# A change to a kernel

A Trainium2 kernel in raw Bass. Each change is traced through the code before it is run; then its result is given, and at the end why.

## The inputs

From the reference program:

~~~python
D_MODEL = 1024
BATCH = 1
SEQ = 256
DEPTH = 1
PLE_DIM = 256
D_CONF = D_MODEL // 2
D_SC = D_MODEL // 2
N_GROUPS_CONF = 8
N_GROUPS_SC = 8
CONF_KERNEL = 31
SC_KERNEL = 3
FFN_KERNEL = 3
D_FF = 2816
EPS = 1e-6
W_IN_COLS = 2 * D_CONF + 3 * D_SC + 2 * D_MODEL
HEAD_DIM = 64
SWA_Q_HEADS = 8
SWA_KV_HEADS = 2
SWA_GROUP = SWA_Q_HEADS // SWA_KV_HEADS
WINDOW = 128
DIFF_HEADS = 4
DIFF_V_DIM = 2 * HEAD_DIM
SWA_WIDTH = SWA_Q_HEADS * HEAD_DIM
DIFF_WIDTH = DIFF_HEADS * DIFF_V_DIM
MIX_WIDTH = SWA_WIDTH + DIFF_WIDTH
QA_COLS = SWA_Q_HEADS * HEAD_DIM
KA_COLS = SWA_KV_HEADS * HEAD_DIM
VA_COLS = SWA_KV_HEADS * HEAD_DIM
QB_COLS = DIFF_HEADS * 2 * HEAD_DIM
KB_COLS = DIFF_HEADS * 2 * HEAD_DIM
VB_COLS = DIFF_HEADS * DIFF_V_DIM
IN_COLS = QA_COLS + KA_COLS + VA_COLS + QB_COLS + KB_COLS + VB_COLS
Q_BLOCK = 128
D_FF_2 = 4 * D_MODEL
CONV_WIDTH = 3
_drawn_inputs = setup_inputs
def setup_inputs(seed=0):
    out = dict(first_inputs(seed))
    for name, value in second_inputs(seed + 1).items():
        if name != "x":
            out[name + "_2"] = value
    return out
def setup_inputs(seed=0):
    import zlib
    import numpy as np
    out = dict(_drawn_inputs(seed))
    spreads = {}
    factors = {'b_gate': 8.0,
     'ln_a_b': 4.768,
     'conv_f_b': 4.076,
     'g_ple': 5.335,
     'diff_lq1_2': 6.161,
     'diff_lk1_2': 5.218,
     'conv_b_2': 3.421,
     'diff_lq2_2': 64.0,
     'diff_lk2_2': 64.0}
    for name, (base, spread) in spreads.items():
        noise = np.random.default_rng([zlib.crc32(name.encode()), seed]).standard_normal(out[name].shape)
        drawn = base * np.exp(spread * noise) if base else spread * noise
        out[name] = __import__('jax').numpy.asarray(drawn.astype(out[name].dtype))
    for name, factor in factors.items():
        out[name] = (out[name] * factor).astype(out[name].dtype)
    return out
~~~

## The kernel

This version passes the check below. Parts that the changes do not touch are left out, as marked.

~~~python
import math
from contextlib import ExitStack
import numpy as np
import concourse.bass as bass
from concourse import mybir
P = 128
TOK = 256
D = 1024
DC = D // P
D_CONF = D_SC = 512
CK = D_CONF // P
TAPS_A, TAPS_B, TAPS_F = 31, 3, 3
# ... lines 13 to 17 left out
HD = 64
# ... lines 19 to 22 left out
PHASES = [
    ("in", 36, 8), ("b_out", 4, 8), ("ple", 4, 4), ("a_out", 4, 8), ("o", 8, 8),
    ("up", 2 * FC, 8), ("down", 16, 11), ("gate", 8, 8),
    ("in2", 18, 8), ("out2", 8, 8), ("up2", 2 * FC2, 8), ("down2", 32, 8),
]
UNIT0, BLOCKS, UNITS = {}, {}, {}
_n = 0
for _name, _units, _blocks in PHASES:
    UNIT0[_name], BLOCKS[_name], UNITS[_name] = _n, _blocks, _units
    _n += _units
N_UNITS = _n
RING = 4
LEAD = 3
def unit_blocks(u):
    for name, units, blocks in PHASES:
        if UNIT0[name] <= u < UNIT0[name] + units:
# ... lines 39 to 45 stand in the diff
IN2_TILES = [("k_a", 0), ("q_a", 0), ("v_a", 0), ("q_a", 1), ("q_a", 2), ("q_a", 3), ("k_b", 0),
             ("q_b", 0), ("k_b", 1), ("q_b", 1), ("v_b", 0), ("k_b", 2), ("v_b", 1), ("q_b", 2),
             ("k_b", 3), ("v_b", 2), ("q_b", 3), ("v_b", 3)]
COPIED = {tile: n + 1 for n, tile in enumerate(IN2_TILES)}
V_TILES = [tile for tile in IN2_TILES if tile[0][0] == "v"]
LATE_Y = 5
OUT2_BEGUN = 4
def make_steps():
    steps = [dict(unit=u if u < len(IN2_TILES) else None, copies=[], v_trans=None, score=None,
                  trans=None, pv=None, y_sum=None, y_scale=None, y_chunks=[], out2=None)
             for u in range(23)]
    for u, tile in enumerate(IN2_TILES):
        at = max(u, 2)
        steps[at]["copies"].append((tile, u))
        if tile in V_TILES:
            steps[at + 1]["v_trans"] = V_TILES.index(tile)
    for m in range(N_MAPS):
        steps[m + 3]["score"], steps[m + 4]["trans"], steps[m + 5]["pv"] = m, m, m
# ... lines 64 to 70 stand in the diff
            step["out2"] = (n - len(IN2_TILES), there)
        there += len(step["y_chunks"])
    return steps
STEPS = make_steps()
# ... lines 75 to 82 stand in the diff
assert TILE0["in2"] + len(IN2_TILE) == TILE0["out2"]
CHUNK0 = {}
_n = 0
for _name, _chunks in [("h_in", DC), ("s", CK), ("a", CK), ("mix", DC), ("f", FC), ("y", DC), ("f2", FC2)]:
    CHUNK0[_name] = _n
    _n += _chunks
DEFERRED0 = {"in": 0, "up": DC, "gate": 2 * DC, "in2": 3 * DC, "up2": 4 * DC}
IN_DEFERRED = 8
NORMS = ["in", "ln", "up", "gate", "final", "post", "up2", "post2"]
NORM = {name: i for i, name in enumerate(NORMS)}
SQ, ADD = {}, {}
for _name in NORMS:
    for _c in range(CK if _name == "ln" else DC):
# ... lines 96 to 99 left out
SQ_SRC0 = {"up": 0, "gate": DC, "final": 2 * DC, "up2": 3 * DC}
SCALES = {"in": 1, "up": 2, "gate": 3, "final": 4, "up2": 5}
SCALED0 = {"in": 0, "up": IN_DEFERRED, "gate": IN_DEFERRED + 2 * FC,
           "up2": IN_DEFERRED + 2 * FC + DC}
# ... lines 104 to 106 left out
FF_CHUNK0 = {"up": CHUNK0["f"], "up2": CHUNK0["f2"]}
CONV_STEPS = [{5: 1, 6: 2, 7: 3}.get(u, 0) if u < 8 else (2 if u % 3 < 2 else 1) if u < 20 else
              3 if u < 24 else 2 for u in range(36)]
assert sum(CONV_STEPS) >= 2 * TAPS_A
IN_CHUNKS = [[], [0], [1, 2], [3, 4], [5, 6], [7], [], []]
# ... lines 112 to 119 stand in the diff
            ("conv_f_w", FC * TAPS_F), ("conv_f_b", FC), ("g_ple", DC), ("g_final", DC),
            ("attn_pre_g_2", DC), ("swa_out_g_2", 4), ("diff_subln_g_2", 1), ("attn_post_g_2", DC),
            ("ffn_pre_g_2", DC), ("conv_w_2", 2 * FC2 * TAPS_F), ("conv_b_2", 2 * FC2),
# ... lines 123 to 142 left out
def tile_release():
    r = {}
    for i in range(CK):
# ... lines 146 to 149 left out
        r[TILE0["ple"] + i] = ("branch_ready", i + 1)
        r[TILE0["a_out"] + i] = ("mix_step", 4 + i + 1)
    for n in range(2 * DC):
        r[20 + n] = ("gates_ready", n + 1)
    for c in range(DC):
        r[TILE0["o"] + c] = ("sq_src", SQ_SRC0["up"] + c + 1)
        r[TILE0["down"] + c] = ("sq_src", SQ_SRC0["gate"] + c + 1)
        r[TILE0["gate"] + c] = ("pg_ready", c + 1)
        r[TILE0["out2"] + c] = ("branch_ready", 4 + c + 1)
        r[TILE0["down2"] + c] = ("branch_ready", 4 + DC + c + 1)
    for j in range(FC):
        r[TILE0["up"] + 2 * j] = ("taps_done", 2 * j + 2)
        r[TILE0["up"] + 2 * j + 1] = ("src_ready", CHUNK0["f"] + j + 1)
# ... lines 163 to 169 stand in the diff
def build(nc, d):
    f32, f32r = mybir.dt.float32, mybir.dt.float32r
    ALU, ACT, AX = mybir.AluOpType, mybir.ActivationFunctionType, mybir.AxisListType
    ds = bass.ds
    with ExitStack() as ctx:
        sem = lambda name: ctx.enter_context(nc.semaphore(name))
        at = [(nc.sbuf_base + 63) // 32 * 32]
        def sb(name, shape, dt=f32, offset=None):
            size = 4 * math.prod(shape[1:])
            size = (size + 31) // 32 * 32
            if offset is not None:
                return nc.alloc_sbuf_tensor_at(name, shape, dt, offset=offset)
            t = nc.alloc_sbuf_tensor_at(name, shape, dt, offset=at[0])
# ... lines 183 to 194 left out
        tmp = [sb(f"tmp{i}", [P, TOK]) for i in range(4)]
# ... lines 196 to 213 left out
        ev = [sb(f"ev{i}", [P, TOK]) for i in range(4)]
# ... lines 215 to 229 left out
        conv = place("conv", [P, CK, TOK])
# ... lines 231 to 233 left out
        a_hi, a_lo = place("a_hi", [P, CK, TOK], f32r), place("a_lo", [P, CK, TOK], f32r)
# ... lines 235 to 248 left out
        y_hi, y_lo = place("y_hi", [P, DC, TOK], f32r), place("y_lo", [P, DC, TOK], f32r)
# ... lines 250 to 258 left out
        bank = [ctx.enter_context(nc.psum_tensor(f"bank{i}", [P, 512], f32)) for i in range(8)]
        stat, rbc = bank[4], bank[5]
        a_pad = [bank[6], bank[7], bank[4], bank[5]]
# ... lines 262 to 268 stand in the diff
        g_first_in, ident_in, dist_in = sem("g_first_in"), sem("ident_in"), sem("dist_in")
        vec_in, const_in, p_in = sem("vec_in"), sem("const_in"), sem("p_in")
        raw_in = [sem(f"raw_in{i}") for i in range(RING)]
        hi_ready = sem("hi_ready")
        lo_ready = [sem(f"lo_ready{i}") for i in range(RING)]
        unit_done = sem("unit_done")
        src_ready = sem("src_ready")
        op_hi, op_lo = sem("op_hi"), sem("op_lo")
# ... lines 277 to 294 left out
        sig_ready = sem("sig_ready")
        pad_ready = sem("pad_ready")
        conv_step = sem("conv_step")
# ... lines 298 to 303 stand in the diff
        branch_ready = sem("branch_ready")
        tap_ready = sem("tap_ready")
        taps_done = sem("taps_done")
# ... lines 307 to 325 left out
        yT_done = sem("yT_done")
# ... lines 327 to 332 left out
        def _(sp):
# ... lines 334 to 358 left out
            for name, units, _ in PHASES:
# ... lines 360 to 368 left out
                if name == "gate":
                    sp.wait_ge(unit_done, UNIT0["gate"])
# ... lines 371 to 378 left out
        def _(pool):
            nc.gpsimd.memset(minus_half[:], -0.5).then_inc(pool_const, 1)
            pool.wait_ge(pool_const, 1)
            def rest_of_unit(u, it=0, blocks=None):
                if u < N_UNITS and on_pool(u):
                    s, n = slot(u), (blocks or unit_blocks(u)) * P
                    pool.wait_ge(hi_ready, RING * it + (u + 1))
                    nc.gpsimd.tensor_tensor(w_lo[s][:, 0:n], raw[s][:, 0:n],
                                            w_hi[s][:, 0:n].bitcast(f32), ALU.subtract
                                            ).then_inc(lo_ready[s], 1)
            def add_square(name, c):
                if (name, c) not in ADD:
                    return
                n = ADD[name, c]
                pool.wait_ge(sq_ready, SQ[name, c])
                if c > 1:
                    pool.wait_ge(sum_ready, ADD[name, c - 1])
                total = sumsq[:, 1 if name == "final_g" else 0, :]
                nc.gpsimd.tensor_tensor(total, sq[(n - 1) % 4][:], total, ALU.add
                                        ).then_inc(sum_ready, 1)
            steps = [0]
            def small_step():
                steps[0] += 1
                return pow_step, 1
            def after_small():
                pool.wait_ge(pow_step, steps[0])
# ... lines 405 to 408 left out
            for c in range(DC):
                add_square("in", c)
            power("in")
            for u in range(1, UNIT0["b_out"] + 1):
# ... lines 413 to 422 stand in the diff
                add_square("up", c)
            for j in range(RING):
                rest_of_unit(UNIT0["up"] + j + LEAD)
                if j == 0:
                    power("up")
            with pool.Fori(1, FC // 2, 1) as it:
                for j in range(RING):
                    if UNIT0["up"] + j + LEAD < UNIT0["up"] + RING:
                        rest_of_unit(UNIT0["up"] + j + LEAD, it, 8)
                    else:
                        rest_of_unit(UNIT0["up"] + j + LEAD, it, BLOCKS["down"])
            for c in range(DC):
                rest_of_unit(UNIT0["down"] + 2 * c + LEAD)
                rest_of_unit(UNIT0["down"] + 2 * c + 1 + LEAD)
                if c > 0:
# ... lines 438 to 451 stand in the diff
                                    ).then_inc(*small_step())
            after_small()
            nc.gpsimd.tensor_tensor(rstd_sq[:], rstd[:], rstd[:], ALU.mult
                                    ).then_inc(*small_step())
            after_small()
            nc.gpsimd.tensor_tensor(mean_sq[:, 2:4], rstd_sq[:], mean_sq[:, 2:4], ALU.mult
                                    ).then_inc(*small_step())
            after_small()
            nc.gpsimd.tensor_scalar(mean_sq[:, 2:4], mean_sq[:, 2:4], EPS, None, ALU.add
# ... lines 461 to 468 left out
            for n, step in enumerate(STEPS):
# ... lines 470 to 476 left out
                if 3 <= n < 3 + DC:
                    c = n - 3
                    if c == 0:
                        pool.wait_ge(h_lo_ready, DEFERRED0["in2"] + DC)
                        pool.wait_ge(scales_ready, SCALES["final"])
                        pool.wait_ge(vec_in, 16)
                    nc.gpsimd.tensor_scalar(X[:, c, :], X[:, c, :], vcol("g_final", c), None,
                                            ALU.mult).then_inc(x_final, 1)
# ... lines 485 to 519 left out
        def _(act):
            def round_unit(u, it=0, blocks=None):
                s, n = slot(u), (blocks or unit_blocks(u)) * P
                act.wait_ge(raw_in[s], 16 * it + 16 * (u // RING + 1))
                if u >= RING:
                    act.wait_ge(unit_done, RING * it + (u - RING + 1))
                nc.scalar.activation(w_hi[s][:, 0:n], raw[s][:, 0:n], ACT.Copy).then_inc(hi_ready, 1)
            def ahead(u):
                if u + LEAD < N_UNITS:
                    round_unit(u + LEAD)
            def square(name, c, source, scale=1.0):
# ... lines 531 to 539 left out
                nc.scalar.activation(to, source, ACT.Square, scale=scale).then_inc(sq_ready, 1)
            def gained(name, c, gain):
                nc.scalar.activation((h2_hi if name in ("in", "in2") else h_hi)[:, c, :],
                                     X[:, c, :], ACT.Copy, scale=gain).then_inc(h_hi_ready, 1)
# ... lines 544 to 547 left out
            def keep_scales(name, parts=1):
                act.wait_ge(rbc_ready, NORM[name] + 1)
                nc.scalar.activation(scales[:, 0:parts, :].rearrange("p s t -> p (s t)"),
                                     rbc[:, 0:parts * TOK], ACT.Copy).then_inc(scales_ready, 1)
            def round_chunk(n, hi):
                act.wait_ge(src_ready, n + 1)
                nc.scalar.activation(hi, src[n % 2][:], ACT.Copy).then_inc(op_hi, 1)
# ... lines 555 to 580 left out
            for i in range(CK):
                for r in range(3):
                    u = 8 + 3 * i + r
                    ahead(u)
                    if r == 0:
                        act.wait_ge(unit_done, u + 1)
# ... lines 587 to 592 left out
            for n in range(2 * DC):
                u = 20 + n
                ahead(u)
                if n == 1:
                    round_chunk(CHUNK0["s"] + CK - 1, s_hi[:, CK - 1, :])
                act.wait_ge(unit_done, u + 1)
                g, c, b = (gate_b, n, DC + n) if n < DC else (gate_a, n - DC, n - DC)
                nc.scalar.activation(g[:, c, :], bank[slot(u)][:, 0:TOK], ACT.Sigmoid,
                                     bias=vcol("b_gate", b)).then_inc(gates_ready, 1)
            for i in range(4):
                ahead(UNIT0["b_out"] + i)
                if i == 0:
                    for c in range(CK):
                        act.wait_ge(ln_step, c + 1)
                        square("ln", c, conv[:, c, :])
            def keep_embedding(i):
                act.wait_ge(unit_done, UNIT0["ple"] + i + 1)
# ... lines 610 to 637 stand in the diff
                    round_chunk(CHUNK0["mix"] + c, h2_hi[:, c, :])
            for c in range(DC):
                ahead(UNIT0["o"] + c)
                gained_and_squared("up", "up", c, vcol("g_ffn", c))
            def round_hidden(n0, j, q):
                act.wait_ge(src_ready, j + (n0 + 1))
                nc.scalar.activation(f_hi[:, ds(j, 1), :], src[q][:], ACT.Copy).then_inc(op_hi, 1)
            def gelu(name, j, q, per_pair):
                act.wait_ge(taps_done, 2 * per_pair * j + (TAPS_DONE0[name] + 2))
                nc.scalar.activation(ev[q][:], cg[q][:], ACT.Gelu_apprx_tanh).then_inc(gelu_ready, 1)
            def feed_forward(name, it, value_conv, w, b, first=False, last_blocks=None):
                base, t0, n0 = UNIT0[name], TILE0[name], FF_CHUNK0[name]
                per_pair = 2 if value_conv else 1
                for n in range(RING):
# ... lines 652 to 660 left out
                    if r == 0 or value_conv:
                        act.wait_ge(scaled, RING * it + (SCALED0[name] + n + 1))
                        col = per_pair * j + r
                        nc.scalar.activation((cg if r == 0 else cv)[q][:],
                                             bank[slot(t0 + n)][:, 0:TOK], ACT.Identity,
                                             bias=vcol(b, col), scale=vcol(w, 3 * col + 2)
# ... lines 667 to 674 left out
            for n in range(DC):
# ... lines 676 to 678 left out
                ahead(UNIT0["down"] + 2 * n + 1)
                if n == 0:
                    round_hidden(CHUNK0["f"], FC - 1, 1)
                if n > 0:
                    gained_and_squared("gate", "gate", n - 1, vcol("g_ple", n - 1))
            gained_and_squared("gate", "gate", DC - 1, vcol("g_ple", DC - 1))
            def final_chunk(c):
                gained_and_squared("final", "in2", c, gg[:, c:c + 1])
                square("final_g", c, X[:, c, :], vcol("g_final", c))
            act.wait_ge(gg_ready, 1)
            for c in range(DC):
# ... lines 690 to 705 stand in the diff
                to = v_a[:] if kind == "v_a" else v_b[:, :, P * h:P * (h + 1)]
                nc.scalar.activation(to, bank[slot(IN2_TILE["v_T", i])][:, 0:TOK].rearrange(
                    "p (b n) -> p b n", b=2), ACT.Copy).then_inc(v_ready, 1)
            def exps(m):
# ... lines 710 to 713 left out
                for b, (lo, hi) in enumerate(((0, P), (P, 3 * P))):
                    nc.scalar.activation(prob[m % 2][:, lo:hi], score[m % 2][:, lo:hi], ACT.Exp,
                                         bias=neg_max[:, m, b:b + 1],
                                         accum_out=row_sum[:, m, b:b + 1]).then_inc(exp_done, 1)
                if kind == "swa":
                    nc.scalar.activation(sink_exp[:, m, :], neg_max[:, m, :], ACT.Exp,
                                         bias=sinks[:, h:h + 1]).then_inc(sink_done, 1)
# ... lines 721 to 753 left out
            def keep_branch(name, norm, c, unit, gain):
                act.wait_ge(unit_done, unit + 1)
# ... lines 756 to 782 left out
        def _(dve):
            def rest_of_unit(u, it=0, blocks=None):
                if on_pool(u):
                    return
                s, n = slot(u), (blocks or unit_blocks(u)) * P
                dve.wait_ge(hi_ready, RING * it + (u + 1))
                nc.vector.tensor_tensor(w_lo[s][:, 0:n], raw[s][:, 0:n],
                                        w_hi[s][:, 0:n].bitcast(f32), ALU.subtract
                                        ).then_inc(lo_ready[s], 1)
            def ahead(u):
                if u + LEAD < N_UNITS:
                    rest_of_unit(u + LEAD)
# ... lines 795 to 800 left out
            def mean_square(name):
                dve.wait_ge(stat_ready, NORM[name] + 1)
                if name == "final":
                    nc.vector.tensor_copy(mean_sq[:, 2:4], stat[:, 2:4])
                nc.vector.tensor_scalar(mean_sq[:, 0:2], stat[:, 0:2], EPS, None, ALU.add
                                        ).then_inc(ms_ready, 1)
            def scale_tile(name, n, t, u, it=0):
                dve.wait_ge(unit_done, RING * it + (u + 1))
# ... lines 809 to 811 left out
                nc.vector.tensor_tensor(tile, tile, scales[:, 0, :], ALU.mult).then_inc(scaled, 1)
# ... lines 813 to 815 left out
            def rest_of_chunk(n, hi, lo):
                dve.wait_ge(op_hi, n + 1)
                nc.vector.tensor_tensor(lo, src[n % 2][:], hi.bitcast(f32), ALU.subtract
                                        ).then_inc(op_lo, 1)
# ... lines 820 to 855 left out
            for u in range(IN_DEFERRED):
# ... lines 857 to 862 left out
                for c in IN_CHUNKS[u]:
                    n = CHUNK0["h_in"] + c
                    src_free(n)
                    nc.vector.scalar_tensor_tensor(src[n % 2][:], X[:, c, :], g_first[:, c:c + 1],
                                                   scales[:, 0, :], ALU.mult, ALU.mult
                                                   ).then_inc(src_ready, 1)
# ... lines 869 to 889 left out
            for c in range(2):
                dve.wait_ge(p_hi_ready, c + 1)
                nc.vector.tensor_tensor(p_lo[:, c, :], p_raw[:, c, :], p_hi[:, c, :].bitcast(f32),
                                        ALU.subtract).then_inc(p_lo_ready, 1)
            for i in range(CK):
                for r in range(3):
# ... lines 896 to 899 left out
                    if r == 1:
                        dve.wait_ge(sig_ready, CK + i + 1)
                        dve.wait_ge(unit_done, u + 1)
                        nc.vector.tensor_tensor(cv_pad[:, i, TAPS_B - 1:], bank[slot(u)][:, 0:TOK],
                                                ev[i][:], ALU.mult).then_inc(pad_ready, 1)
                    conv_beside(u)
                    if r == 2:
                        n, sc = CHUNK0["s"] + i, sconv[:, i % 2, :]
                        dve.wait_ge(pad_ready, CK + i + 1)
# ... lines 909 to 911 left out
                        for tap in (0, 1):
                            dve.wait_ge(sconv_step, 3 * i + 1 + tap)
                            nc.vector.scalar_tensor_tensor(sc, cv_pad[:, i, tap:tap + TOK],
                                                           vcol("conv_b_w", 3 * i + tap), sc,
                                                           ALU.mult, ALU.add).then_inc(sconv_step, 1)
                        dve.wait_ge(sconv_step, 3 * i + 3)
                        dve.wait_ge(unit_done, u + 1)
                        src_free(n)
                        nc.vector.tensor_tensor(src[n % 2][:], bank[slot(u)][:, 0:TOK], sc, ALU.mult
                                                ).then_inc(src_ready, 1)
            for n in range(2 * DC):
                ahead(20 + n)
# ... lines 924 to 964 stand in the diff
                dve.wait_ge(unit_done, u + 1)
                dve.wait_ge(gates_ready, 2 * DC)
                nc.vector.tensor_tensor(gate_a[:, 2 * i:2 * i + 2, :],
                                        bank[slot(TILE0["a_out"] + i)][:],
                                        gate_a[:, 2 * i:2 * i + 2, :], ALU.mult
                                        ).then_inc(mix_step, 1)
                dve.wait_ge(mix_step, 4 + i + 1)
                for c in (2 * i, 2 * i + 1):
                    n = CHUNK0["mix"] + c
                    src_free(n)
                    nc.vector.tensor_tensor(src[n % 2][:], gate_a[:, c, :], mix[:, c, :], ALU.add
                                            ).then_inc(src_ready, 1)
# ... lines 977 to 995 left out
            def tap(name, k, tile, c, source, col, w):
# ... lines 997 to 1000 left out
                nc.vector.scalar_tensor_tensor(c[:, k:TOK], source[:, 0:TOK - k],
                                               vcol(w, 3 * col + (2 - k)), c[:, k:TOK],
                                               ALU.mult, ALU.add).then_inc(taps_done, 1)
            def value_tap(name, k, j, q, w):
                tap(name, k, 2 * j + 1, cv[q], bank[slot(TILE0[name] + 2 * q + 1)], 2 * j + 1, w)
            def multiply(name, j, q, value_conv):
# ... lines 1007 to 1014 left out
                nc.vector.tensor_tensor(src[q][:], value, ev[q][:], ALU.mult
                                        ).then_inc(src_ready, 1)
# ... lines 1017 to 1048 left out
            for c in range(DC):
                u = UNIT0["down"] + 2 * c
                ahead(u)
                if c == 0:
                    rest_of_hidden(CHUNK0["f"], FC - 2, 0)
                    multiply("up", FC - 1, 1, False)
                ahead(u + 1)
                if c == 0:
                    rest_of_hidden(CHUNK0["f"], FC - 1, 1)
                add_to_x("gate", c, bank[slot(TILE0["down"] + c)][:, 0:TOK], (unit_done, u + 2))
                if c > 0:
                    gained_rest("gate", c - 1, vcol("g_ple", c - 1))
            gained_rest("gate", DC - 1, vcol("g_ple", DC - 1))
# ... lines 1062 to 1067 stand in the diff
                if c > 0:
                    dve.wait_ge(pg_ready, c)
                    nc.vector.tensor_tensor(tmp[(c - 1) % 4][:], ev[(c - 1) % 4][:],
                                            branch[:, c - 1, :], ALU.mult).then_inc(res_step, 1)
                if c > 1:
# ... lines 1073 to 1081 stand in the diff
                dve.wait_ge(unit_done, UNIT0["in2"] + unit + 1)
                dve.wait_ge(scales_ready, SCALES["final"])
                scale = HD ** -0.5 if kind[0] == "q" else 1.0
                v = V_TILES.index(tile) if tile in V_TILES else 0
# ... lines 1086 to 1089 left out
                nc.vector.scalar_tensor_tensor(to, source[:, 0:TOK], scale, scales[:, 0, :],
                                               ALU.mult, ALU.mult).then_inc(copied, 1)
            def biased_max(m):
# ... lines 1093 to 1099 left out
                nc.vector.scalar_tensor_tensor(score[m % 2][:], dist[:, 0 if kind == "swa" else 1, :],
                                               -slope, score_ps[m % 2][:, 0:3 * P],
                                               ALU.mult, ALU.add).then_inc(bias_done, 1)
# ... lines 1103 to 1107 left out
                if kind == "swa":
                    nc.vector.tensor_scalar(neg_max[:, m, :], row_max[:, m, :], sinks[:, h:h + 1],
                                            -1.0, ALU.max, ALU.mult).then_inc(negmax_done, 1)
# ... lines 1111 to 1113 left out
            def denominators(m):
# ... lines 1115 to 1118 left out
                if kind == "swa":
                    dve.wait_ge(sink_done, m + 1)
                    nc.vector.tensor_tensor(denom[:, m, :], row_sum[:, m, :], sink_exp[:, m, :],
                                            ALU.add).then_inc(den_done, 1)
# ... lines 1123 to 1125 left out
                if kind == "diff" and part == 1:
                    dve.wait_ge(den_done, n + 1)
                    dve.wait_ge(lam_step, 3)
                    nc.vector.tensor_scalar(rden[:, m, :], rden[:, m, :], neg_lam[:, 0:1], None,
                                            ALU.mult).then_inc(den_done, 1)
            def scaled_output(m):
# ... lines 1132 to 1134 left out
                for b in range(2):
# ... lines 1136 to 1140 left out
                    else:
# ... lines 1142 to 1145 left out
                        else:
                            dve.wait_ge(y_done, 2 * m)
                            nc.vector.scalar_tensor_tensor(y, pv, rden[:, m, b:b + 1], y, ALU.mult,
                                                           ALU.add).then_inc(y_done, 1)
            def y_mean_square(i):
                dve.wait_ge(y_ss_done, 2 * (i + 1))
                nc.vector.tensor_scalar(y_ms[:, i, :], y_ss[:, i, :], 1.0 / (512 if i == 0 else P),
                                        EPS, ALU.mult, ALU.add).then_inc(y_ms_done, 1)
            def y_scaled(i):
                dve.wait_ge(y_rstd_done, i + 1)
                for b in range(2):
                    y = y_a[:, b, :] if i == 0 else y_b[:, b, P * (i - 1):P * i]
                    nc.vector.tensor_scalar(y, y, y_rstd[:, i, b:b + 1], None, ALU.mult
                                            ).then_inc(y_norm, 1)
            def y_gained(c):
                n = CHUNK0["y"] + c
                dve.wait_ge(yT_done, c + 1)
                src_free(n)
                source = y_tile(c)
                if c < 4:
                    nc.vector.tensor_scalar(src[n % 2][:], source, vcol("swa_out_g_2", c), None,
                                            ALU.mult).then_inc(src_ready, 1)
                else:
                    nc.vector.tensor_scalar(src[n % 2][:], source, vcol("diff_subln_g_2", 0),
# ... lines 1170 to 1181 stand in the diff
                    ahead(UNIT0["in2"] + n)
                if n == 0:
                    dve.wait_ge(lam_exp, 1)
                    nc.vector.scalar_tensor_tensor(neg_lam[:], lexp[:, 1:2], LAMBDA_INIT,
                                                   lexp[:, 0:1], ALU.subtract, ALU.subtract
                                                   ).then_inc(lam_step, 1)
                if n == 1:
# ... lines 1189 to 1198 stand in the diff
                    y_scaled(step["y_scale"])
                if 3 <= n <= len(IN2_TILES):
                    ahead(UNIT0["in2"] + n)
            def scale_branch(c):
                nc.vector.tensor_tensor(tmp[c % 4][:], branch[:, c, :], rbc[:, 0:TOK], ALU.mult
                                        ).then_inc(res_step, 1)
            for c in range(1, DC):
                ahead(UNIT0["out2"] + c)
            mean_square("post")
# ... lines 1208 to 1249 left out
        sems = dict(pad_ready=pad_ready, sig_ready=sig_ready, src_ready=src_ready,
# ... lines 1251 to 1254 left out
        def _(pe):
# ... lines 1256 to 1259 left out
            def unit_here(u, it=0):
                pe.wait_ge(lo_ready[slot(u)], it + (u // RING + 1))
# ... lines 1262 to 1276 left out
            def mean_squares(name):
                col = ones_over[:, 0:1] if name == "ln" else ones_over[:, P:P + 1]
                parts = ["final", "final_g"] if name == "final" else [name]
                chunks = CK if name == "ln" else DC
                pe.wait_ge(sum_ready, ADD[parts[-1], chunks - 2])
                pe.wait_ge(sq_ready, SQ[parts[-1], chunks - 1])
                for n in range(len(parts)):
                    for b in range(2):
                        for k, part in enumerate((sumsq, last_sq)):
                            last = nc.tensor.matmul(stat[:, 2 * n + b:2 * n + b + 1],
                                                    part[:, n, b * P:(b + 1) * P], col,
                                                    start=k == 0, stop=k == 1)
                last.then_inc(stat_ready, 1)
            def broadcast_rsqrt(name):
                pe.wait_ge(rstd_ready, NORM[name] + 1)
                for n, values in enumerate([rstd_in2, rstd] if name == "final" else [rstd]):
                    for b in range(2):
                        last = nc.tensor.transpose(
                            rbc[:, (2 * n + b) * P:(2 * n + b + 1) * P],
                            values[:, b:b + 1].broadcast_to([P, P]), ident[:])
                last.then_inc(rbc_ready, 1)
# ... lines 1298 to 1300 left out
            def plain_units(name, count, hi, lo, ready, norm=None):
                for i in range(count):
# ... lines 1303 to 1305 left out
                    products(bank[slot(t)][:, 0:TOK], slot(u), 0, range(DC), hi, lo, True, True,
                             ready if i == 0 else None).then_inc(unit_done, 1)
# ... lines 1308 to 1311 left out
            for u in range(24):
# ... lines 1313 to 1317 left out
                products(bank[slot(u)][:, 0:TOK], slot(u), 0, range(DC), h2_hi if early else h_hi,
                         h2_lo if early else h_lo, True, True, ready).then_inc(unit_done, 1)
# ... lines 1320 to 1325 left out
            with pe.Fori(0, 3, 1) as it:
                for n in range(RING):
                    unit_here(24 + n, it)
                    bank_free(24 + n, it, RING)
                    products(bank[slot(24 + n)][:, 0:TOK], slot(24 + n), 0, range(DC), h_hi, h_lo,
                             True, True).then_inc(unit_done, 1)
            def paired_units(name, i, k, hi, lo, ready):
# ... lines 1333 to 1335 left out
                for half in range(2):
                    last = products(bank[slot(t)][:, half * TOK:(half + 1) * TOK], slot(u), half * k,
                                    range(k), hi, lo, True, True,
                                    ready if i == 0 and half == 0 else None)
                last.then_inc(unit_done, 1)
            for i in range(4):
                paired_units("b_out", i, CK, s_hi, s_lo, chunk_ready("s"))
                if i == 0:
                    for c in range(CK):
                        if c == 0:
                            pe.wait_ge(conv_step, 4 * TAPS_A)
# ... lines 1347 to 1355 stand in the diff
                paired_units("a_out", i, CK, a_hi, a_lo, chunk_ready("a"))
            plain_units("o", DC, h2_hi, h2_lo, chunk_ready("mix"))
            def up_units(name, it, first=False):
                per_it = {"up": (4, 2), "up2": (8, 8)}[name]
                for n in range(RING):
                    u, t = UNIT0[name] + n, TILE0[name] + n
# ... lines 1362 to 1364 left out
                    else:
                        bank_free(t + RING, it - 1, per_it[n % 2])
                    products(bank[slot(t)][:, 0:TOK], slot(u), 0, range(DC), h_hi, h_lo, True, True,
                             deferred_ready(name) if first and n == 0 else None
                             ).then_inc(unit_done, 1)
# ... lines 1370 to 1376 left out
            def down_tile(name, i, t, it, per_tile, ready=None):
                k = BLOCKS[name]
                for r in range(per_tile):
# ... lines 1380 to 1386 left out
                    products(bank[slot(t)][:, 0:TOK], slot(u), 0, range(k * r, k * r + k),
                             f_hi, f_lo, r == 0, r == per_tile - 1, ready).then_inc(unit_done, 1)
# ... lines 1389 to 1391 left out
            def project(u):
                t = IN2_TILE[IN2_TILES[u]]
                unit_here(UNIT0["in2"] + u)
                bank_free(t)
                products(bank[slot(t)][:, 0:TOK], slot(UNIT0["in2"] + u), 0, range(DC), h2_hi, h2_lo,
                         True, True, deferred_ready("in2") if u == 0 else None).then_inc(unit_done, 1)
# ... lines 1398 to 1428 left out
            def value_product(m):
# ... lines 1430 to 1438 left out
                pt = prob_T[m % 2]
                nc.tensor.matmul(pv_ps[:, 0:width], pt[:, 0:P], v[:, 0, cols], start=True, stop=True)
                nc.tensor.matmul(pv_ps[:, width:2 * width], pt[:, P:2 * P], v[:, 0, cols],
                                 start=True, stop=False)
# ... lines 1443 to 1450 stand in the diff
                    pe.wait_ge(src_ready, CHUNK0["y"] + c - 1)
                pe.wait_ge(y_norm, 2 if c < 4 else 2 * (c - 3) + 2)
                for b in range(2):
                    y = (y_a if c < 4 else y_b)[:, b, (c % 4) * P:(c % 4 + 1) * P]
                    last = nc.tensor.transpose(y_tile(c)[:, b * P:(b + 1) * P], y, ident[:])
                last.then_inc(yT_done, 1)
            def out2_part(i, first, end):
                u, t = UNIT0["out2"] + i, TILE0["out2"] + i
# ... lines 1459 to 1461 left out
                last = products(bank[slot(t)][:, 0:TOK], slot(u), first, range(first, end),
                                y_hi, y_lo, first == 0, end == DC, chunk_ready("y"))
                if end == DC:
                    last.then_inc(unit_done, 1)
            for n, step in enumerate(STEPS):
                if n >= len(IN2_TILES) and step["out2"] is not None:
                    i, chunks = step["out2"]
                    out2_part(i, 0, chunks)
                if n == len(STEPS) - 1:
# ... lines 1471 to 1480 stand in the diff
                    broadcast_rsqrt("final")
                if step["pv"] is not None:
                    value_product(step["pv"])
                if step["v_trans"] is not None:
                    transpose_v(step["v_trans"])
                if step["trans"] is not None:
                    transposes(step["trans"])
                if step["score"] is not None:
# ... lines 1489 to 1562 left out
~~~

## The check

Each version is built for the chip and then run in the instruction-level simulator with its race detector on. The run must end, and the outputs must be finite and agree with the reference within bounds. A version can fail by a data race, a semaphore race, a deadlock, NaN or inf, wrong values, a read of memory that it has not written, or a refusal by the build. The simulator fills memory that was never written with NaN and refuses most reads of bytes that still belong to an earlier tile.

## Change 1, to the kernel above

~~~diff
--- before.py
+++ after.py
@@ -39,7 +39,7 @@
             return blocks
 TILE0 = {"in": 0, "b_out": 36, "ple": 40, "a_out": 44, "o": 48, "up": 56, "down": 100,
          "gate": 108, "in2": 116}
-TILE0["out2"] = TILE0["in2"] + 18 + 5 + 5
+TILE0["out2"] = TILE0["in2"] + 18 + 5 + 3
 TILE0["up2"] = TILE0["out2"] + 8
 TILE0["down2"] = TILE0["up2"] + 2 * FC2
 N_MAPS = 16
@@ -64,7 +64,9 @@
     for i in range(5):
         at = (7 if i == 0 else 7 + 2 * i) + 5
         steps[at]["y_sum"], steps[at + 1]["y_scale"] = i, i
-        steps[at + 2]["y_chunks"] = [0, 1, 2, 3] if i == 0 else [3 + i]
+        steps[at + 2]["y_chunks"] = [0, 1] if i == 0 else [3 + i]
+        if i == 0:
+            steps[at + 3]["y_chunks"] = [2, 3]
     there = 0
     for n, step in enumerate(steps):
         if 0 <= n - len(IN2_TILES) < OUT2_BEGUN:
@@ -75,8 +77,8 @@
 BEGUN_WITH = [step["out2"][1] for step in STEPS if step["out2"]]
 IN2_TILE = {}
 for _step in STEPS:
-    _tiles = [("y", _c) for _c in _step["y_chunks"] if _c < LATE_Y]
-    _tiles += [IN2_TILES[_step["unit"]]] if _step["unit"] is not None else []
+    _tiles = [IN2_TILES[_step["unit"]]] if _step["unit"] is not None else []
+    _tiles += [("y", _c) for _c in _step["y_chunks"][:1] if _c < LATE_Y]
     _tiles += [("v_T", _step["v_trans"])] if _step["v_trans"] is not None else []
     for _tile in _tiles:
         IN2_TILE[_tile] = TILE0["in2"] + len(IN2_TILE)
@@ -112,8 +114,12 @@
 def on_pool(u):
     if UNIT0["in2"] <= u < UNIT0["out2"]:
         return u % 2 == 1
+    if u < UNIT0["b_out"]:
+        return 4 <= u and (u % 2 == 1 or u % RING == 0 and u > IN_DEFERRED)
     if u < UNIT0["up"]:
-        return 4 <= u and (u % 2 == 1 or u == UNIT0["a_out"])
+        return u % 2 == 1 or u == UNIT0["a_out"]
+    if UNIT0["gate"] <= u < UNIT0["in2"]:
+        return u % 2 == 1
     return u % RING == 3
 VEC_COLS = [("g_mix", DC), ("b_gate", 2 * DC), ("conv_a_w", CK * TAPS_A), ("conv_a_b", CK),
             ("ln_a_g", CK), ("ln_a_b", CK), ("conv_b_w", CK * TAPS_B), ("g_ffn", DC),
@@ -163,7 +169,7 @@
     for t in range(2 * FC2):
         r[TILE0["up2"] + t] = ("taps_done", TAPS_DONE0["up2"] + 2 * t + 2)
     for tile, t in IN2_TILE.items():
-        r[t] = ("src_ready", CHUNK0["y"] + tile[1] + 1) if tile[0] == "y" else \
+        r[t] = ("src_ready", CHUNK0["y"] + tile[1] + (2 if tile[1] < 4 else 1)) if tile[0] == "y" else \
             ("v_ready", tile[1] + 1) if tile[0] == "v_T" else ("copied", COPIED[tile])
     return r
 RELEASE = tile_release()
@@ -262,7 +268,10 @@
         late_y = [bank[6], bank[7]]
         score_ps, probT_ps, pv_ps = [bank[6], bank[7]], bank[4], bank[5]
         def y_tile(c):
-            return (bank[IN2_TILE["y", c] % RING] if c < LATE_Y else late_y[(c - LATE_Y) % 2])[:, 0:TOK]
+            if c >= LATE_Y:
+                return late_y[(c - LATE_Y) % 2][:, 0:TOK]
+            half = c % 2 if c < 4 else 0
+            return bank[IN2_TILE["y", c - half] % RING][:, half * TOK:(half + 1) * TOK]
         def vcol(name, i):
             return vec[:, ds(COL[name] + i, 1)]
         x_in = [sem(f"x_in{i}") for i in range(4)]
@@ -298,6 +307,7 @@
         sconv_step = sem("sconv_step")
         gates_ready = sem("gates_ready")
         mix_step = sem("mix_step")
+        affine_done = sem("affine_done")
         mean_ready = sem("mean_ready")
         ln_step = sem("ln_step")
         silu_ready = sem("silu_ready")
@@ -413,10 +423,9 @@
                 rest_of_unit(u + LEAD)
             for c in range(CK):
                 add_square("ln", c)
-            for u in (1, 2):
-                rest_of_unit(UNIT0["b_out"] + u + LEAD)
+            rest_of_unit(UNIT0["b_out"] + 1 + LEAD)
             power("ln")
-            for u in range(UNIT0["b_out"] + 3, UNIT0["o"]):
+            for u in range(UNIT0["b_out"] + 2, UNIT0["o"]):
                 rest_of_unit(u + LEAD)
             for c in range(DC):
                 rest_of_unit(UNIT0["o"] + c + LEAD)
@@ -438,14 +447,14 @@
                     add_square("gate", c - 1)
             add_square("gate", DC - 1)
             for c in range(DC):
-                rest_of_unit(UNIT0["gate"] + c + LEAD)
-                if c == 0:
+                if c < DC - 1:
+                    rest_of_unit(UNIT0["gate"] + c + LEAD)
+                if c == 1:
                     power("gate")
-                else:
+                if c > 0:
                     add_square("final", c - 1)
                     add_square("final_g", c - 1)
-            add_square("final", DC - 1)
-            add_square("final_g", DC - 1)
+            rest_of_unit(UNIT0["gate"] + DC - 1 + LEAD)
             rest_of_unit(UNIT0["in2"] + LEAD)
             pool.wait_ge(ms_ready, NORM["final"] + 1)
             nc.gpsimd.tensor_tensor(rstd[:], mean_sq[:, 0:2], minus_half[:, 0:2], ALU.pow
@@ -610,28 +619,26 @@
                 nc.scalar.activation(branch[:, 2 * i:2 * i + 2, :].rearrange("p c t -> p (c t)"),
                                      bank[slot(TILE0["ple"] + i)][:], ACT.Copy
                                      ).then_inc(branch_ready, 1)
-            def affine(c):
+            def silu_sigmoid(c):
                 act.wait_ge(ln_step, CK + c + 1)
-                gain, bias = vcol("ln_a_g", c), vcol("ln_a_b", c)
-                nc.scalar.activation(ev[c][:], conv[:, c, :], ACT.Sigmoid, bias=bias, scale=gain)
-                nc.scalar.activation(tmp[c][:], conv[:, c, :], ACT.Identity, bias=bias, scale=gain
+                nc.scalar.activation(ev[c][:], conv[:, c, :], ACT.Sigmoid,
+                                     bias=vcol("ln_a_b", c), scale=vcol("ln_a_g", c)
                                      ).then_inc(silu_ready, 1)
+            def round_a(c):
+                round_chunk(CHUNK0["a"] + c, a_hi[:, c, :])
+            silu_sigmoid(0)
+            silu_sigmoid(1)
+            round_a(0)
             ahead(UNIT0["ple"])
-            affine(0)
+            silu_sigmoid(2)
+            round_a(1)
+            silu_sigmoid(3)
+            round_a(2)
             keep_embedding(0)
-            ahead(UNIT0["ple"] + 1)
-            affine(1)
-            round_chunk(CHUNK0["a"], a_hi[:, 0, :])
-            keep_embedding(1)
-            affine(2)
-            round_chunk(CHUNK0["a"] + 1, a_hi[:, 1, :])
-            affine(3)
-            round_chunk(CHUNK0["a"] + 2, a_hi[:, 2, :])
-            ahead(UNIT0["ple"] + 2)
-            round_chunk(CHUNK0["a"] + 3, a_hi[:, 3, :])
-            keep_embedding(2)
-            ahead(UNIT0["ple"] + 3)
-            keep_embedding(3)
+            round_a(3)
+            for i in range(1, 4):
+                ahead(UNIT0["ple"] + i)
+                keep_embedding(i)
             for i in range(4):
                 ahead(UNIT0["a_out"] + i)
                 for c in (2 * i, 2 * i + 1):
@@ -690,16 +697,19 @@
                 u = UNIT0["gate"] + c
                 if c == 0:
                     ahead(u)
+                    ahead(u + 1)
                     keep_scales("gate")
                 act.wait_ge(scaled, SCALED0["gate"] + c + 1)
                 if c >= 4:
                     act.wait_ge(res_step, c - 4 + 1)
                 nc.scalar.activation(ev[c % 4][:], bank[slot(TILE0["gate"] + c)][:, 0:TOK],
                                      ACT.Sigmoid).then_inc(pg_ready, 1)
+                if 1 < c < DC - 1:
+                    ahead(u)
                 if c > 0:
-                    ahead(u)
                     final_chunk(c - 1)
             final_chunk(DC - 1)
+            ahead(UNIT0["gate"] + DC - 1)
             def copy_v(i):
                 kind, h = V_TILES[i]
                 act.wait_ge(vT_done, i + 1)
@@ -924,41 +934,60 @@
                 if n == 1:
                     rest_of_chunk(CHUNK0["s"] + CK - 1, s_hi[:, CK - 1, :], s_lo[:, CK - 1, :])
                 conv_beside(20 + n)
-            for i in range(4):
-                u = UNIT0["b_out"] + i
-                ahead(u)
-                dve.wait_ge(unit_done, u + 1)
+            def gate_branch(i):
+                dve.wait_ge(unit_done, UNIT0["b_out"] + i + 1)
                 dve.wait_ge(gates_ready, DC)
                 nc.vector.tensor_tensor(mix[:, 2 * i:2 * i + 2, :],
                                         bank[slot(TILE0["b_out"] + i)][:],
                                         gate_b[:, 2 * i:2 * i + 2, :], ALU.mult
                                         ).then_inc(mix_step, 1)
-                if i == 0:
-                    dve.wait_ge(mean_ready, 1)
-                    for c in range(CK):
-                        nc.vector.tensor_tensor(conv[:, c, :], conv[:, c, :], rbc[:, 0:TOK],
-                                                ALU.subtract).then_inc(ln_step, 1)
-                if i == 2:
-                    mean_square("ln")
-            ahead(UNIT0["ple"])
+            ahead(UNIT0["b_out"])
+            gate_branch(0)
+            dve.wait_ge(mean_ready, 1)
+            for c in range(CK):
+                nc.vector.tensor_tensor(conv[:, c, :], conv[:, c, :], rbc[:, 0:TOK],
+                                        ALU.subtract).then_inc(ln_step, 1)
+            ahead(UNIT0["b_out"] + 1)
+            gate_branch(1)
+            mean_square("ln")
+            ahead(UNIT0["b_out"] + 2)
+            gate_branch(2)
+            ahead(UNIT0["b_out"] + 3)
             dve.wait_ge(rbc_ready, NORM["ln"] + 1)
+            def scale_chunk(c):
+                nc.vector.tensor_tensor(conv[:, c, :], conv[:, c, :], rbc[:, 0:TOK], ALU.mult
+                                        ).then_inc(ln_step, 1)
+            def affine(c):
+                dve.wait_ge(ln_step, CK + c + 1)
+                nc.vector.tensor_scalar(tmp[c][:], conv[:, c, :], vcol("ln_a_g", c),
+                                        vcol("ln_a_b", c), ALU.mult, ALU.add).then_inc(affine_done, 1)
             def silu_chunk(c):
                 n = CHUNK0["a"] + c
                 dve.wait_ge(silu_ready, c + 1)
+                dve.wait_ge(affine_done, c + 1)
                 src_free(n)
                 nc.vector.tensor_tensor(src[n % 2][:], tmp[c][:], ev[c][:], ALU.mult
                                         ).then_inc(src_ready, 1)
-            for c in range(CK):
-                nc.vector.tensor_tensor(conv[:, c, :], conv[:, c, :], rbc[:, 0:TOK], ALU.mult
-                                        ).then_inc(ln_step, 1)
-                if c > 0:
-                    silu_chunk(c - 1)
-                if c > 1:
-                    rest_of_chunk(CHUNK0["a"] + c - 2, a_hi[:, c - 2, :], a_lo[:, c - 2, :])
-            silu_chunk(CK - 1)
-            for c in (CK - 2, CK - 1):
+            def rest_a(c):
                 rest_of_chunk(CHUNK0["a"] + c, a_hi[:, c, :], a_lo[:, c, :])
-            for i in range(1, 4):
+            scale_chunk(0)
+            scale_chunk(1)
+            affine(0)
+            silu_chunk(0)
+            affine(1)
+            silu_chunk(1)
+            scale_chunk(2)
+            rest_a(0)
+            affine(2)
+            scale_chunk(3)
+            silu_chunk(2)
+            rest_a(1)
+            affine(3)
+            gate_branch(3)
+            silu_chunk(3)
+            rest_a(2)
+            rest_a(3)
+            for i in range(4):
                 ahead(UNIT0["ple"] + i)
             for i in range(4):
                 u = UNIT0["a_out"] + i
@@ -1062,6 +1091,7 @@
             for c in range(DC + 1):
                 if c == 0:
                     ahead(UNIT0["gate"])
+                    ahead(UNIT0["gate"] + 1)
                     mean_square("gate")
                 if c < DC:
                     scale_tile("gate", c, TILE0["gate"] + c, UNIT0["gate"] + c)
@@ -1073,9 +1103,10 @@
                     gained_rest("in2", c - 2, gg[:, c - 2:c - 1])
                 if c > 0:
                     add_to_x("final", c - 1, tmp[(c - 1) % 4][:], (res_step, c))
-                if 0 < c < DC:
+                if 1 < c < DC - 1:
                     ahead(UNIT0["gate"] + c)
             gained_rest("in2", DC - 1, gg[:, DC - 1:DC])
+            ahead(UNIT0["gate"] + DC - 1)
             def copy_out(tile, unit):
                 kind, i = tile
                 source = bank[slot(IN2_TILE[tile])]
@@ -1170,12 +1201,6 @@
                                             1.0 - LAMBDA_INIT, ALU.mult, ALU.mult
                                             ).then_inc(src_ready, 1)
             for n, step in enumerate(STEPS):
-                for k, c in enumerate(step["y_chunks"]):
-                    y_gained(c)
-                    if k > 0:
-                        rest_of_chunk(CHUNK0["y"] + c - 1, y_hi[:, c - 1, :], y_lo[:, c - 1, :])
-                if step["y_chunks"]:
-                    rest_of_chunk(CHUNK0["y"] + c, y_hi[:, c, :], y_lo[:, c, :])
                 if step["y_scale"] is not None:
                     y_mean_square(step["y_scale"])
                 if n < 3:
@@ -1189,10 +1214,14 @@
                     mean_square("final")
                 for tile, unit in step["copies"]:
                     copy_out(tile, unit)
+                for c in step["y_chunks"]:
+                    y_gained(c)
                 if step["trans"] is not None:
                     denominators(step["trans"])
                 if step["pv"] is not None:
                     scaled_output(step["pv"])
+                for c in step["y_chunks"]:
+                    rest_of_chunk(CHUNK0["y"] + c, y_hi[:, c, :], y_lo[:, c, :])
                 if step["score"] is not None:
                     biased_max(step["score"])
                 if step["y_scale"] is not None:
@@ -1347,9 +1376,10 @@
                         last = nc.tensor.matmul(rbc[:, 0:TOK], ones_over[:, 0:P], conv[:, c, :],
                                                 start=c == 0, stop=c == CK - 1)
                     last.then_inc(mean_ready, 1)
+                if i == 1:
+                    mean_squares("ln")
                 if i == 2:
-                    mean_squares("ln")
-            broadcast_rsqrt("ln")
+                    broadcast_rsqrt("ln")
             for i in range(4):
                 paired_units("ple", i, 2, p_hi, p_lo, lambda k: (p_lo_ready, k + 1))
             for i in range(4):
@@ -1443,8 +1473,10 @@
                 nc.tensor.matmul(pv_ps[:, width:2 * width], pt[:, 2 * P:3 * P], v[:, 1, cols],
                                  start=False, stop=True).then_inc(pv_done, 1)
             def y_transposes(c):
-                if c < LATE_Y:
+                if ("y", c) in IN2_TILE:
                     bank_free(IN2_TILE["y", c])
+                elif c < LATE_Y:
+                    pass
                 elif c < LATE_Y + 2:
                     pe.wait_ge(bias_done, N_MAPS - 1 + c - LATE_Y)
                 else:
@@ -1471,10 +1503,10 @@
                     for i, chunks in enumerate(BEGUN_WITH):
                         if chunks < DC - 1:
                             out2_part(i, chunks, DC - 1)
+                if step["unit"] is not None:
+                    project(step["unit"])
                 for c in step["y_chunks"]:
                     y_transposes(c)
-                if step["unit"] is not None:
-                    project(step["unit"])
                 if n == 1:
                     mean_squares("final")
                 if n == 2:
~~~

### Trace

1. The hunks in order.
- H1: `TILE0["out2"]` goes from +28 to +26 tiles.
- H2: y chunks 0,1 stay at step 14; chunks 2,3 move to step 15.
- H3: `IN2_TILE` order becomes unit, y, v_T; only the first y chunk of a step gets a tile.
- H4: `on_pool` gives Pool more units in "in" and "gate".
- H5: the release of a y tile below 4 needs `src_ready` +2.
- H6: `y_tile` packs two chunks into the halves of one bank.
- H7: new semaphore `affine_done`.
- H8: Pool, `power("ln")` moves one unit earlier.
- H9: Pool gate loop reordered; the last `add_square` pair is dropped.
- H10: ACT keeps only the Sigmoid of the affine; reordered.
- H11: ACT gate loop, `ahead` calls moved.
- H12: DVE writes `tmp[c]`; `gate_branch(3)` is delayed.
- H13, H14: DVE gate loop, `ahead` calls moved.
- H15, H16: DVE `y_gained` moves after `copy_out`, `rest_of_chunk` after `scaled_output`.
- H17: PE, `mean_squares("ln")` at i=1, `broadcast_rsqrt("ln")` at i=2.
- H18, H19: PE, no `bank_free` for chunks 1 and 3; `project` before `y_transposes`.

2. Tile count (H1 to H3). There are 18 units, 5 v_T tiles, and y tiles 0, 2, 4, so 26, and the assert holds. The later `TILE0` values shift by 2 together. `y_chunks` at steps 14, 15, 16, 18, 20, 22 do not overwrite each other. `BEGUN_WITH` at steps 18 to 21 is 5, 6, 6, 7, as before.

3. Tile numbers. The v units are 2, 10, 12, 15, 17, so v_T falls at steps 3, 11, 13, 16, 18. Offsets from 116:
- step 13: u13=15, vT2=16
- step 14: u14=17, y0=18
- step 15: u15=19, y2=20
- step 16: u16=21, y4=22, vT3=23
- step 17: u17=24
- step 18: vT4=25

As 116 mod 4 = 0, y0 lies in bank 2, y2 in bank 0, y4 in bank 2. The out2 tiles 142 to 145 take banks 2, 3, 0, 1. PE's allocation order (project, y, v_trans) matches H3. The body of `bank_free` is left out.

4. Does `out2_part(3, ...)` at step 21 meet vT4 in bank 1? Tile 145 follows tile 141 (vT4), released by `v_ready` 5 from the step-18 transpose. Tile 142 at step 18 follows y4, released by `src_ready` y+5 at step 16. Both releases come earlier than the reuse.

5. Two chunks in one bank (H6, H16, H18). At step 14 PE runs `y_transposes(0)` into bank 2, columns 0:256, and `last.then_inc(yT_done, 1)` makes the count 1. It then runs `y_transposes(1)`: `("y", 1)` is not in `IN2_TILE`, so `elif c < LATE_Y: pass` is taken. The only wait left is `pe.wait_ge(y_norm, 2 if c < 4 ...)`, already met. PE writes bank 2, columns 256:512, all 128 partitions.

6. DVE `y_gained(0)` waits `dve.wait_ge(yT_done, c + 1)`, which is 1, then `src_free`, then reads `y_tile(0)`, bank 2 columns 0:256. Does anything earlier on DVE imply that PE finished chunk 1? At step 14 DVE first runs `copy_out` of unit 14, waiting `unit_done` of `project(14)`. H19 places that project before both transposes, so it says nothing about them. `src_free` is left out; by its use it concerns the SBUF buffer `src`. PE's later work at step 14 (pv, trans, score) is awaited by DVE only after `y_gained`.

7. So the DVE read of chunk 0 and the PE transposes of chunk 1 are unordered in one bank. The Trainium skill, "PSUM — Partial Sum Buffer", states that a TensorE write and a VectorE read on the same bank and quadrant at once collide, also on disjoint columns, and that guarding must go by bank. The increment of `yT_done` releases DVE just as the next transposes start. Before the change each chunk had its own tile and bank. The same pattern recurs at step 15 in bank 0 with chunks 2 and 3. This is a PSUM bank conflict with no printed line closing it.

8. Release of packed tiles (H5). y4 reuses bank 2 after `src_ready` y+2, which is `y_gained(1)`. u17 reuses bank 0 after y+4, which is `y_gained(3)`. Both halves are covered.

9. The ln banks (H12, H17). `stat` is bank 4 and `rbc` bank 5. PE's broadcast overwrites `rbc` after `rstd_ready`, which follows `ms_ready`, `stat_ready` and `sq_ready` of chunk 3, and that square waited `ln_step` 4, the last subtract reading `rbc`. `scale_chunk(c)` follows `rbc_ready`, which by the same chain follows the squares and subtracts.

10. Is there a cycle in ln? PE i=2 needs `rstd_ready`. Pool's `power("ln")` first does unit 40, which needs ACT's `ahead(37)`: `unit_done` 37, met after PE i=0. Unit 40 is no longer Pool's, since 40 is even and not below 36, so that call is empty there and DVE's `ahead(37)` does it before `mean_square("ln")`. DVE's `ahead(39)` handles unit 42 and needs `unit_done` 39, which PE increments before the broadcast. No cycle forms.

11. `affine(c)` is a `tensor_scalar` with two fp32 pointer scalars in SBUF, which is legal. It waits `ln_step` CK+c+1, and `silu_chunk` waits both `silu_ready` and `affine_done`. ACT order: sigmoid 0, 1, `round_a(0)`, unit 43 (needs `unit_done` 40, PE i=3, unit 39 long ready), sigmoid 2, and so on. DVE's `rest_a(c)` each follow a reachable `round_a(c)`. `gate_branch(3)` frees tile 39 for ple tile 43, and still increments `mix_step` fourth. ACT's `keep_embedding(0)` needs ple unit 40, whose tile waits only on `gate_branch(0)`.

12. `tmp[c]` is now written by DVE. The name and the reads are unchanged.

13. Gate phase (H9, H11, H13, H14). Offsets rounded on ACT and DVE: 0, 1, 2 to 6 in the loop, 7 after, so each comes once and in order, and `hi_ready` counts hold. `ahead(gate+1)` waits for gate unit 0, a PE product that does not need `power("gate")`; the scale is applied later in `scale_tile`. The value of `UNIT0["gate"]` depends on FC; from `TILE0`, 2·FC = 44, so gate = 116 and the odd units 119, 121, 123 go to Pool. Pool at c=1 handles unit 120, an empty call, then `power("gate")`. The dropped `add_square(..., DC - 1)` returns early when the key is not in `ADD`, and PE waits only `ADD[..., chunks - 2]`.

14. `on_pool` is shared by Pool and DVE, so each unit has exactly one owner. In "in", DVE keeps only even units; the DVE `ahead` calls there are partly left out, and Pool's loop `range(1, UNIT0["b_out"] + 1)` covers units 4 to 39.

15. Weighing. Counts, releases and the reordered waits close, and no deadlock appears. The one open place is step 7: an unordered PE write and DVE read in bank 2 at step 14, and again in bank 0 at step 15. The missing order holds on every schedule, and the check counts a bank conflict as a data race. A detector working by bytes alone would let the disjoint halves through, which leaves some chance of a pass. The forecast is a data race.

Verdict before the run: it fails with a data race (chance of passing: 30 in 100).

### Result

The version failed with a data race.

~~~text
PsumBankConflict: PSUM bank conflict (core 0): DVE READ(bank2) and the earlier PE WRITE(bank2) both use PSUM bank 2, partitions 0-31, and nothing orders them: the earlier instruction is PE instruction #3561 and engine DVE is only synchronized with PE instructions through #3559.
Prior Instruction I-6892 :  PE Matmult out=[dt.float32@bank2_set+384:[[512, 128], [1, 128]]] in=[dt.float32@ident_82_set:[[128, 128], [1, 128]], dt.float32@y_a_134_set+640:[[1024, 128], [1, 128]]] start_tensor_calc=True stop_tensor_calc=True is_transpose=True tile_size=(128, 128) tile_position=(0, 0)  update:S[yT_done]++1
Current Instruction I-3472 : DVE TensorScalarPtr wait:S[op_lo]>=45 out=[dt.float32@src0_67_set:[[256, 128], [1, 256]]] in=[dt.float32@bank2_set:[[512, 128], [1, 256]], dt.float32@vec_81_set+292:[[577, 128], [1, 1]]] op0=AluOpType.mult reverse0=False op1=AluOpType.bypass reverse1=False apply_transpose=False is_tensor_scalar_addr=False is_scalar_tensor_tensor=False is_tensor_tensor_scan=False negate_second_output=False  update:S[src_ready]++1
~~~

## Trying a fix

Steps 5 to 7 found this. #3561, updating `yT_done`, is chunk 1's second transpose (`bank2` +384, `y_a` +640); DVE's `src0` read of bank 2 is chunk 0, ordered through #3559. The read must await the bank's last transpose; chunks 2 and 3 need the same.

~~~diff
--- before.py
+++ after.py
@@ -1191,5 +1191,5 @@
             def y_gained(c):
                 n = CHUNK0["y"] + c
-                dve.wait_ge(yT_done, c + 1)
+                dve.wait_ge(yT_done, c // 2 * 2 + 2 if c < 4 else c + 1)
                 src_free(n)
                 source = y_tile(c)
~~~

Chunks 0 and 1 now wait for `yT_done` 2, chunks 2 and 3 for 4, so no transpose into the packed bank is outstanding when DVE reads it. No cycle arises: chunk 1 needs only `y_norm` 2, as chunk 0 does, and chunk 3 has no further wait. Later increments come from PE after the counted ones. The remaining risk is a hidden fault in later attention steps, whose ACT order is left out; a pass is likely. Chance of passing: 83 in 100.

The patched version passed the check.

The run confirms that waiting for the end of the bank's last transpose orders both packed banks as far as the detector sees; the patched version was not run on a chip. It cures the fault. The overlap that it removes, of `y_gained(0)` with chunk 1's transposes and of `y_gained(2)` with chunk 3's, was the fault itself; the packing stays. The order could also be made on the other side, by PE waiting for `src_ready` of the first chunk before it transposes the second; that was not run. The other hunks passed together, and none is proven alone.

## Why change 1 failed

The rule is that of the Trainium skill, "PSUM — Partial Sum Buffer": two engines on one bank and quadrant must be ordered, even on disjoint columns. Before the change each chunk below `LATE_Y` had its own tile, so a wait for `c + 1` covered all that PE wrote there. A chip would be harmed when the accesses overlap: that page reports a collision error and wrong data for the reader (not run here).

The trace in hindsight. Steps 5 to 7 decided it and hold. The tile offsets of step 3 recount correctly: y0 = 18, y2 = 20, y4 = 22.

Step 10 is false in "Unit 40 is no longer Pool's": the old `on_pool` also returned false for unit 40, which is even and not `UNIT0["a_out"]` = 44. Its count `unit_done` 37 for `round_unit(40)` is right. Step 14 is false in "DVE keeps only even units": `4 <= u` also leaves the odd units 1 and 3 off Pool. Step 13's list of odd gate units on Pool omits 117, which Pool takes in its "down" loop at c = 7. None of these touches the cause.

The result settles step 15's doubt: between two engines in one PSUM bank and quadrant, the detector judges by bank, not by bytes. The bank 0 case of step 7 is not in the message; the patched version's wait of 4 covers it. Steps 4, 6, 8, 13 and 14 rested on left-out lines (`bank_free`, `src_free`, `ADD`, FC, DVE `ahead` calls); the patched version keeps those hunks and passes.

To carry over. When a change packs two PE outputs into halves of one PSUM bank, check that the read of one half is ordered against every PE write to that bank in the same quadrants, not only against the write of its own half. Either the reader waits for the completion of the other half's write, as here, or PE waits for the read before it writes the other half.
